# A change to a kernel

A Trainium2 kernel in raw Bass. Each change is traced through the code before it is run; then its result is given, and at the end why.

## The inputs

From the reference program:

~~~python
D_MODEL = 1024
BATCH = 1
SEQ = 256
DEPTH = 2
DEC_BATCH = 8
DEC_SEQ = 1
PAST_LEN = 2048
PAGE_SIZE = 128
D_MIX = D_MODEL
D_CONV = D_MIX // 2
D_LRU = D_MIX - D_CONV
N_LRU_HEADS = 8
LRU_HEAD_DIM = D_LRU // N_LRU_HEADS
SHORT_CONV_W = 3
LRU_CONV_W = 4
LRU_C = 8.0
D_IN = 3 * D_CONV + 2 * D_LRU
N_MEM = 256
N_MEM_HEADS = 4
MEM_HEAD_DIM = D_MODEL // N_MEM_HEADS
D_FF = 2816
N_EXPERTS = 8
TOP_K = 2
D_FF_EXPERT = 1408
N_DENSE = (DEPTH + 1) // 2
N_MOE = DEPTH // 2
EPS = 1e-6
kernel_name = 'hybrid_shortconv_rglru_xattn_moe_step'
~~~

The reference program's inputs, by name, type and shape:

~~~text
x_prompt: float32 [1, 256, 1024]
x_sample: float32 [8, 1, 1024]
state_shortconv: float32 [2, 8, 2, 512]
state_lru_conv: float32 [2, 8, 3, 512]
state_lru_h: float32 [2, 8, 512]
cache_mem_k: float32 [2, 8, 256, 4, 256]
cache_mem_v: float32 [2, 8, 256, 4, 256]
mem_prompt: float32 [1, 256, 1024]
norm_mix: float32 [2, 1024]
w_in: float32 [2, 1024, 2560]
w_short_conv: float32 [2, 3, 512]
w_lru_conv: float32 [2, 4, 512]
b_lru_conv: float32 [2, 512]
w_lru_a: float32 [2, 8, 64, 64]
b_lru_a: float32 [2, 512]
w_lru_x: float32 [2, 8, 64, 64]
b_lru_x: float32 [2, 512]
lru_lambda: float32 [2, 512]
norm_conv_out: float32 [2, 512]
norm_lru_out: float32 [2, 512]
w_mix_out: float32 [2, 1024, 1024]
norm_xattn: float32 [2, 1024]
norm_mem: float32 [2, 1024]
w_q: float32 [2, 1024, 1024]
w_k: float32 [2, 1024, 1024]
w_v: float32 [2, 1024, 1024]
w_o: float32 [2, 1024, 1024]
norm_ffn: float32 [2, 1024]
w_ff_gate: float32 [1, 1024, 2816]
w_ff_up: float32 [1, 1024, 2816]
w_ff_down: float32 [1, 2816, 1024]
w_router: float32 [1, 1024, 8]
w_moe_gate: float32 [1, 8, 1024, 1408]
w_moe_up: float32 [1, 8, 1024, 1408]
w_moe_down: float32 [1, 8, 1408, 1024]
norm_final: float32 [1024]
~~~

## The kernel

This version passes the check below. Parts that the changes do not touch are left out, as marked.

~~~python
import concourse.bass as bass
from concourse import mybir
from contextlib import ExitStack
import numpy as np
D = 1024
KT = D // 128
SEQ, DEC = 256, 8
T = SEQ + DEC
DEPTH = 2
G = 4
NZ = 20
MEM = 256
# ... lines 13 to 15 left out
E, FE = 8, 1408
FET = FE // 128
# ... lines 18 to 20 left out
CW = 2816
DW = 2048
GQ, DQ = 352, 256
TT = ((0, 128), (128, 128), (256, 8))
PAIR_CHUNKS = 24
CACHES = 16
HW = 1536
PH = {"k": (0, 4), "in": (4, 10), "v": (14, 4), "mix": (18, 4), "q": (22, 4), "o": (26, 4)}
LAYER_CHUNKS = 30
FFN_CHUNKS = 30
LAYER0 = (0, LAYER_CHUNKS + FFN_CHUNKS)
# ... lines 32 to 38 stand in the diff
def fills(k):
    return k // RAWS + 1 + (CACHES // RAWS) * sum(k >= LAYER0[l] + PH["o"][0] for l in range(DEPTH))
ZL, ZG, ZC, ZX, ZB = 0, 4, 8, 12, 16
# ... lines 42 to 51 left out
def build(nc, x_in, mem_in, pk_in, dense_in, gu_in, down_in, moe_in, lru_in, router_in, cache_in,
          y_out, k_out, v_out, small_out):
    f32, f32r, bf16, i32, u32 = (mybir.dt.float32, mybir.dt.float32r, mybir.dt.bfloat16,
                                 mybir.dt.int32, mybir.dt.uint32)
    ALU, ACT, AX = mybir.AluOpType, mybir.ActivationFunctionType, mybir.AxisListType
    ctx = ExitStack()
    with ctx:
        def sb(name, shape, dt=f32):
            return ctx.enter_context(nc.sbuf_tensor(name, shape, dt))
        def sem(name):
            return ctx.enter_context(nc.semaphore(name))
        raw = sb("raw", [128, RAWS, CW])
        whi = [sb(f"whi{i}", [128, HW], f32r) for i in range(4)]
        wlo = [sb(f"wlo{i}", [128, HW], f32r) for i in range(4)]
        x = sb("x", [128, KT, T])
        a_hi = sb("a_hi", [128, KT, T], f32r)
        a_lo = sb("a_lo", [128, KT, T], f32r)
        pk = sb("pk", [128, DEPTH, NPK])
        ones = sb("ones", [128, 128])
        ident = sb("ident", [128, 128])
# ... lines 72 to 81 left out
        def at(name, offset, shape, dt=f32):
            size = int(np.prod(shape[1:])) * (2 if dt == bf16 else 4)
            assert offset + size <= AREA * 4, name
            return nc.alloc_sbuf_tensor_at(name, shape, dt, offset=base + offset)
# ... lines 86 to 109 left out
        ht_hi = at("ht_hi", 0, [128, 3, D], f32r)
        ht_lo = at("ht_lo", 12288, [128, 3, D], f32r)
        wr_hi = at("wr_hi", 24576, [128, KT, 128], f32r)
        wr_lo = at("wr_lo", 28672, [128, KT, 128], f32r)
        xg_hi = at("xg_hi", 24576, [128, KT, 256], f32r)
        xg_lo = at("xg_lo", 32768, [128, KT, 256], f32r)
        oh = at("oh", 40960, [128, 3, 256], f32r)
# ... lines 117 to 126 stand in the diff
        lt = at("lt", 34592, [128, 3, E])
        top = at("top", 34688, [128, 3, 8])
        topi = at("topi", 34784, [128, 3, 8], u32)
        topf = at("topf", 34880, [128, 3, 8])
        m1 = at("m1", 34976, [128, 3, E])
        m2 = at("m2", 35072, [128, 3, E])
        msk = at("msk", 35168, [128, 3, E], bf16)
        gt = at("gt", 35232, [128, 3, 4])
        tri = at("tri", 35296, [128, 128], bf16)
# ... lines 136 to 146 stand in the diff
        s_par, s_x, s_mem, s_lruw, s_small, s_kv, s_y, s_rw = (sem(n) for n in (
            "params_in", "x_in", "mem_in", "lru_w_in", "small_out", "kv_out", "y_out", "router_in"))
        consts, dve_c = sem("consts"), sem("dve_chain")
        n_sq, n_ss, n_rt, n_h, n_hi, n_lo = (sem(n) for n in (
            "norm_squares", "norm_sum", "norm_root", "norm_scaled", "norm_hi", "norm_lo"))
        xc_done, gates_mm, gates_act, gate_a, u_w, u_sq = (sem(n) for n in (
            "xc_done", "gates_mm", "gates_act", "lru_a_done", "lru_w_done", "lru_root"))
        gelu_done, sm_done, lruw_zero = sem("gelu_done"), sem("small_ready"), sem("lru_w_zero")
        sc_mm, sc_max, sc_exp, sc_nrm, pt_mm, pt_cp, ov_mm, at_hi, at_lo = (sem(n) for n in (
            "score_mm", "score_max", "score_exp", "probs_ready", "probs_t_mm", "probs_t_ready", "attn_mm",
            "attn_hi", "attn_lo"))
# ... lines 158 to 170 stand in the diff
            "moe_silu", "moe_h", "moe_ht_mm", "moe_ht_hi", "moe_ht_lo", "moe_y_hi", "moe_y_lo", "scatter_mm",
            "scatter_added"))
        class Chain:
            def __init__(self, eng, s):
                self.eng, self.sem, self.n, self.off = eng, s, 0, 0
            def __call__(self, ins):
                ins.then_inc(self.sem, 1)
                self.n += 1
            def wait(self):
# ... lines 180 to 185 stand in the diff
        SPLITS = ["m0", "mix0", "g0", "xattn0", "ffn0", "m1", "mix1", "g1", "xattn1", "ffn1", "fin"]
        def nh_of(name, k):
            return KT * SPLITS.index(name) + k
        def pair_of(name, k):
            return 4 * SPLITS.index(name) + k
# ... lines 191 to 197 left out
        def _(sp):
            def load(src, off, k, width):
                if k >= RAWS:
                    sp.wait_ge(lo_done, off * 2 + (2 * k - 6))
                sp.dma_start(raw[:, k % RAWS, 0:width], src).then_inc(raw_full[k % RAWS], 16)
# ... lines 203 to 248 left out
        def _(pool):
# ... lines 250 to 253 left out
            pool.affine_select(out=ident[:], in_=ident[:], compare_op=ALU.not_equal, fill=1.0, base=0,
                               pattern=[[-1, 128]], channel_multiplier=1).then_inc(consts, 1)
            for l in range(DEPTH):
                L = LAYER0[l]
                if l:
                    pool.wait_ge(pe_done, 2 * L)
                pool.memset(lru_w[:], 0.0).then_inc(lruw_zero, 1)
                pool.wait_ge(lruw_zero, l + 1)
                for m in range(2):
                    for half in range(2):
                        q = slice(64 * half, 64 * half + 64)
                        pool.dma_start(lru_w[q, m, :, q], lru_in[l, m, half]).then_inc(s_lruw, 16)
                pool.wait_ge(evac, L + 4)
                pool.dma_start(k_out[l], kt[:]).then_inc(s_kv, 16)
                pool.wait_ge(evac, L + 12)
                pool.tensor_tensor(z[:, ZC:ZC + G], z[:, ZC:ZC + G], z[:, ZX:ZX + G], ALU.mult).then_inc(cx_done, 1)
                pool.wait_ge(evac, L + 18)
                pool.dma_start(v_out[l], vt[:]).then_inc(s_kv, 16)
                pool.wait_ge(sm_done, l + 1)
                pool.dma_start(small_out[l], sml[:]).then_inc(s_small, 16)
                pool.wait_ge(n_lo, pair_of(f"xattn{l}", 4))
                pool.memset(qm[:], 0.0).then_inc(zeros, 1)
# ... lines 276 to 282 stand in the diff
            pool.iota(iot_i[:], pattern=[[1, 128]], base=0, channel_multiplier=0).then_inc(consts, 1)
            pool.memset(one_b[:], 1.0).then_inc(consts, 1)
            pool.memset(valid[:], 1.0).then_inc(consts, 1)
            pool.wait_ge(consts, 9)
            pool.affine_select(out=valid[:, 2], in_=valid[:, 2], compare_op=ALU.is_gt, fill=0.0, base=DEC,
                               pattern=[[0, E]], channel_multiplier=-1).then_inc(consts, 1)
            pool.affine_select(out=tri[:], in_=one_b[:], compare_op=ALU.is_gt, fill=0.0, base=0,
                               pattern=[[1, 128]], channel_multiplier=-1).then_inc(consts, 1)
        @block.scalar
        def _(act):
            def hi(off, k, s):
# ... lines 294 to 297 left out
                if m >= 4:
                    act.wait_ge(pe_done, off * 2 + (m - 3))
                act.activation(whi[m % 4][:, 0:w], raw[:, k % RAWS, c:c + w], ACT.Copy).then_inc(hi_done, 1)
            def step(off, k, body=None, first=False):
                if not first:
                    hi(off, k + 2, 0)
                if body:
                    body()
                if first:
                    hi(off, k + 2, 0)
                hi(off, k + 2, 1)
# ... lines 309 to 320 left out
            def x_square(k, j, buf):
                def body():
                    act.wait_ge(evac, k + 1)
                    square(buf[:, 2 * j:2 * j + 2], x[:, 2 * j:2 * j + 2])
# ... lines 325 to 342 left out
            for l in range(DEPTH):
# ... lines 344 to 351 left out
                def sigmoids(t0):
                    def body():
                        for t in (t0, t0 + 1):
                            act.wait_ge(gates_mm, G * l + t + 1)
                            act.activation(rg[:, t], ps[:, 4 + 2 * (t % 2), 0:T], ACT.Sigmoid,
                                           bias=P[:, PK["b_a"] + t:PK["b_a"] + t + 1]).then_inc(gates_act, 1)
                            act.activation(ig[:, t], ps[:, 5 + 2 * (t % 2), 0:T], ACT.Sigmoid,
                                           bias=P[:, PK["b_x"] + t:PK["b_x"] + t + 1]).then_inc(gates_act, 1)
# ... lines 360 to 411 left out
                for g in range(2):
                    act.activation(a_hi[:, :, SEQ + 4 * g:SEQ + 4 * g + 4], sample_out(g), ACT.Copy).then_inc(at_hi, 1)
# ... lines 414 to 417 left out
                if l == 0:
                    norm_hi("m1", lambda k: hf[:, k:k + 2, 0:MEM], m_hi)
                    act.wait_ge(n_lo, pair_of("m1", 4))
                    def silu(off, k):
                        def body():
                            act.wait_ge(pe_done, off * 2 + (2 * k + 2))
                            act.wait_ge(evac, off + (k - 1))
                            act.activation(sg[k % 2][:], ps[:, 2 * (k % 2), 0:T], ACT.Silu).then_inc(silu_done, 1)
                        return body
                    with act.Fori(0, 5) as i:
                        for u in range(RAWS):
                            step(i * RAWS, GU0 + u, silu(i * RAWS, GU0 + u))
                    for k in range(GU0 + 20, GU0 + 22):
                        step(0, k, silu(0, k))
# ... lines 432 to 475 stand in the diff
            root("fin", 1.0 / D)
        @block.vector
        def _(dve):
# ... lines 479 to 482 left out
            def lo(off, k, s):
# ... lines 484 to 486 left out
                dve.tensor_tensor(wlo[m % 4][:, 0:w], raw[:, k % RAWS, c:c + w], whi[m % 4][:, 0:w].bitcast(f32),
                                  ALU.subtract).then_inc(lo_done, 1)
# ... lines 489 to 491 left out
            def step(off, k, read, extra=None, first=None, split=True):
                if first:
                    first()
                if split:
                    lo(off, k + 2, 0)
                dve.wait_ge(pe_done, off * 2 + (2 * k + 2))
                read().then_inc(evac, 1)
                if extra:
                    dve.wait_ge(evac, off + (k + 1))
                    extra()
                if split:
                    lo(off, k + 2, 1)
# ... lines 504 to 536 left out
            for k in range(KT):
                ins = dve.tensor_tensor(memn[:, k], memn[:, k], rstd[:, 0:MEM], ALU.mult)
# ... lines 539 to 567 left out
            for i, c in enumerate((-8.0, 8.0)):
                ins = dve.tensor_scalar(nsp[:, :, i, :], spt[:, 2], c, None, ALU.mult)
                chain(ins)
            for l in range(DEPTH):
# ... lines 572 to 677 left out
                for h in range(HEADS):
                    ins = dve.tensor_copy(
# ... lines 680 to 693 left out
                for h in range(HEADS):
# ... lines 695 to 698 left out
                    for t in range(2):
                        ins = dve.tensor_scalar(pr[h % 2][:, t], pr[h % 2][:, t], stat[:, 24 + 2 * h + t:25 + 2 * h + t],
# ... lines 701 to 717 left out
                chain.wait()
                dve.tensor_scalar(ps_s[:], ps_s[:], stat[:, 35:36], None, ALU.mult).then_inc(ss_nrm, 1)
# ... lines 720 to 734 left out
                for g in range(2):
                    c = SEQ + 4 * g
                    dve.tensor_tensor(a_lo[:, :, c:c + 4], sample_out(g), a_hi[:, :, c:c + 4].bitcast(f32),
# ... lines 738 to 743 stand in the diff
                    dve.wait_ge(s_kv, 32)
                    dve.wait_ge(n_lo, pair_of("m1", 4))
                    def gated(off, j, last=False):
# ... lines 747 to 749 left out
                        dve.tensor_tensor(hff[k % 2][:], sg[k % 2][:], ps[:, 2 * (k % 2) + 1, 0:T],
                                          ALU.mult).then_inc(evac, 1)
                        lo(off, k + 2, 1)
                        dve.wait_ge(evac, off + (k + 1))
                        chain(dve.tensor_copy(h_hi[:, off + j, :], hff[k % 2][:]))
                        chain.wait()
                        ins = dve.tensor_tensor(h_lo[:, off + j, :], hff[k % 2][:], h_hi[:, off + j, :].bitcast(f32),
                                                ALU.subtract)
                        if last:
                            ins.then_inc(ff_h, 1)
# ... lines 760 to 763 left out
                    chain.off, chain.n = 0, chain.n + 4 * RAWS
                    gated(0, 20)
                    gated(0, 21, True)
# ... lines 767 to 789 stand in the diff
            chain.wait()
            for i, (c0, w) in enumerate(TT):
                chain(dve.tensor_copy(lt[0:w, i], ps[0:w, 1, i * E:(i + 1) * E]))
            chain.wait()
            for i in range(3):
                chain(dve.max(top[:, i], lt[:, i]))
            chain.wait()
            for i in range(3):
                chain(dve.max_index(topi[:, i], top[:, i], lt[:, i]))
            dve.tensor_tensor(gt[:, :, 0], top[:, :, 1], top[:, :, 0], ALU.subtract).then_inc(g_in, 1)
            chain.wait()
            chain(dve.tensor_copy(topf[:], topi[:]))
            chain.wait()
            numbers = iot[:, 0:E].unsqueeze(1).to_broadcast([128, 3, E])
            for c, m in ((0, m1), (1, m2)):
                chain(dve.tensor_tensor(m[:], numbers, topf[:, :, c:c + 1].to_broadcast([128, 3, E]), ALU.is_equal))
            chain.wait()
            for m in (m1, m2):
# ... lines 808 to 813 stand in the diff
            chain(dve.reciprocal(gt[:, :, 3], gt[:, :, 2]))
            chain.wait()
            chain(dve.tensor_tensor(gt[:, :, 2], gt[:, :, 1], gt[:, :, 3], ALU.mult))
            chain.wait()
# ... lines 818 to 860 stand in the diff
                            dve.wait_ge(m_silu, it * 8 + (4 * e + q + 1))
                            dve.wait_ge(pe_done, off * 2 + (2 * k + 4))
# ... lines 863 to 889 stand in the diff
            def mm3(out, w_hi, w_lo, m_hi_, m_lo_, first, last):
                pe.matmul(out, w_hi, m_hi_, start=first, stop=False)
                pe.matmul(out, w_hi, m_lo_, start=False, stop=False)
                return pe.matmul(out, w_lo, m_hi_, start=False, stop=last)
            def chunk(off, k, body):
                if not isinstance(off, int) or k >= 2:
                    pe.wait_ge(evac, off + (k - 1))
                for s in range(2):
                    pe.wait_ge(lo_done, off * 2 + (2 * k + s + 1))
                    body(k, s).then_inc(pe_done, 1)
# ... lines 900 to 908 left out
            def proj(m_h, m_l, w):
                def body(k, s):
                    for i in range(KT):
                        last = slab(k, s, i, m_h, m_l, w)
                    return last
# ... lines 914 to 960 left out
            for l in range(DEPTH):
# ... lines 962 to 1069 left out
                pe.matmul(ps[0:8, 7, 0:8], ident[:, 0:8], ident[:, 0:8], start=True, stop=True).then_inc(so_mm, 1)
# ... lines 1071 to 1076 left out
                pe.wait_ge(at_lo, 6 * l + 6)
# ... lines 1078 to 1082 left out
                if l == 0:
                    first_chunk(GU0, "ffn0", a_hi, a_lo, T)
                    chunks(GU0 + 1, 20, by_a)
                    chunk(0, GU0 + 21, by_a)
                    pe.wait_ge(ff_h, 1)
                    for j in range(8):
# ... lines 1089 to 1115 stand in the diff
                    pe.matmul(ps[:, 2, i * E:(i + 1) * E], tri[:] if j == i else one_b[:], msk[:, j],
                              start=j == 0, stop=j == i)
# ... lines 1118 to 1210 stand in the diff
                sum_pair("fin", sq, j)
def kernel(**inputs):
    import concourse.bacc as bacc
# ... lines 1214 to 1230 left out
    for l in range(DEPTH):
        B, C, X, XL, GA = np.split(a["w_in"][l], 5, axis=1)
# ... lines 1233 to 1241 left out
        packs.append(np.concatenate([q.reshape(128, -1) for q in p], axis=1))
    gate, up = (rows(a[k][0], KT).reshape(128, KT, FFT, 128) for k in ("w_ff_gate", "w_ff_up"))
    gu = np.stack([gate, up], axis=0).transpose(3, 1, 0, 2, 4).reshape(FFT, 128, DW)
    down = rows(a["w_ff_down"][0], FFT).reshape(128, FFT, KT, 128).transpose(2, 0, 1, 3).reshape(KT, 128, CW)
# ... lines 1246 to 1252 stand in the diff
    vc = a["cache_mem_v"].reshape(DEPTH, DEC, MT, 128, D).transpose(0, 1, 3, 2, 4).reshape(DEPTH, DEC, 128, DW)
    ins = dict(x_in=x_in, mem_in=mem_in, pk_in=np.stack(packs, axis=1), dense_in=np.stack(layers), gu_in=gu,
               down_in=down, moe_in=moe, lru_in=lru, router_in=router, cache_in=np.concatenate([kc, vc], axis=1))
    outs = dict(y_out=(128, KT, T), k_out=(DEPTH, 128, KT, MEM), v_out=(DEPTH, 128, MT, D),
                small_out=(DEPTH, 128, G, NOC))
    nc = bacc.Bacc("TRN2", target_bir_lowering=False, num_devices=1)
    ins = {f"{k}_dram": c(v) for k, v in ins.items()}
# ... lines 1260 to 1267 left out
    def part(name, n):
# ... lines 1269 to 1273 left out
~~~

## The check

Each version is built for the chip and then run in the instruction-level simulator with its race detector on. The run must end, and the outputs must be finite and agree with the reference within bounds. A version can fail by a data race, a semaphore race, a deadlock, NaN or inf, wrong values, a read of memory that it has not written, or a refusal by the build. The simulator fills memory that was never written with NaN and refuses most reads of bytes that still belong to an earlier tile. The race detector takes semaphore waits and drains, with what follows from them, as order. Queue order serves between TensorE's matmuls and transposes, except in the row-tile case below; on another engine it does not order a compute instruction's write after an earlier compute instruction's read, whatever the distance. It also counts as data races, when nothing orders them, two engines on one PSUM bank and 32-partition quadrant, reads included; two matmuls from different row tiles of one tiling mode into one bank and quadrant; and two Pool instructions in which different Q7 cores both read or both write the same 16 partitions, the cores being counted from each operand's start partition. A wait on an engine's compute instruction covers its earlier compute instructions. Most reads of SBUF or PSUM bytes last written under another tensor's name are refused, padding included.

## Change 1, to the kernel above

~~~diff
--- before.py
+++ after.py
@@ -32,7 +32,7 @@
 GU0, DOWN0 = LAYER_CHUNKS, LAYER_CHUNKS + 22
 MOE0 = LAYER0[1] + LAYER_CHUNKS
 def halves(k):
-    if k >= MOE0 and (k - MOE0) % 12 >= 8:
+    if k >= MOE0 and (k - MOE0) % PAIR_CHUNKS >= 16:
         return (0, 6 * DQ), (6 * DQ, 5 * DQ)
     w = (CW if k >= MOE0 or DOWN0 <= k < LAYER0[1] else DW) // 2
     return (0, w), (w, w)
@@ -117,10 +117,8 @@
         oht = at("oht", 44032, [128, 2, T], f32r)
         sgm = at("sgm", 46144, [128, 2, GQ])
         hm = at("hm", 48960, [128, FE])
-        hx_hi = at("hx_hi", 54592, [128, FET, 128], f32r)
-        hx_lo = at("hx_lo", 60224, [128, FET, 128], f32r)
-        y_hi = at("y_hi", 65856, [128, 2, D], f32r)
-        y_lo = at("y_lo", 74048, [128, 2, D], f32r)
+        hx_hi, hx_lo = ([at(f"{nm}{e}", 54592 + 5632 * (2 * e + part), [128, FET, 128], f32r) for e in range(2)]
+                        for part, nm in enumerate(("hx_hi", "hx_lo")))
         lg = at("lg", 32768, [128, T])
         rw = at("rw", 33824, [128, KT, E])
         iot_i = at("iot_i", 34080, [128, 128], i32)
@@ -136,11 +134,11 @@
         one_b = at("one_b", 35552, [128, 128], bf16)
         cnt = at("cnt", 35808, [128, 8])
         valid = at("valid", 35840, [128, 3, E])
-        iot = at("iot", 82240, [128, 128])
-        comb = at("comb", 82752, [128, 3, E])
-        rk = at("rk", 82848, [128, 3, E])
-        cnt_i = at("cnt_i", 82944, [128, 8], i32)
-        gs = at("gs", 82976, [128, 2])
+        iot = at("iot", 79488, [128, 128])
+        comb = at("comb", 80000, [128, 3, E + 2])
+        rk = at("rk", 80128, [128, 3, 4, E])
+        cnt_i = at("cnt_i", 80512, [128, 8], i32)
+        gs = at("gs", 80544, [128, 2])
         ps = ctx.enter_context(nc.psum_tensor("ps", [128, 8, 512], f32))
         raw_full = [sem(f"raw_full{i}") for i in range(RAWS)]
         hi_done, lo_done, pe_done, evac = sem("hi_done"), sem("lo_done"), sem("pe_done"), sem("evac")
@@ -158,13 +156,14 @@
         q_ready, qm_ready, ss_mm, ss_max, ss_exp, ss_nrm, st_mm, st_cp, so_mm, so_cp, sot_mm = (sem(n) for n in (
             "q_ready", "qm_ready", "s_score_mm", "s_score_max", "s_score_exp", "s_probs_ready", "s_probs_t_mm",
             "s_probs_t_ready", "s_attn_mm", "s_attn_copied", "s_attn_t_mm"))
+        comb_ready = sem("combine_weights")
         cache_used, zeros, cx_done = sem("cache_used"), sem("masks_zeroed"), sem("short_conv_input")
         silu_done, ff_h = sem("silu_done"), sem("ff_h_ready")
         tk_mm, tk_cp, wr_ready, lg_mm, lg_cp, lt_mm, rk_in, rk_mm, route = (sem(n) for n in (
             "tok_major_mm", "tok_major_copied", "router_split", "logits_mm", "logits_copied", "logits_t_mm",
             "rank_in", "rank_mm", "routed"))
-        tk_cl, g_in, g_exp, sp_in, sp_exp, ya_done, gs_cp = (sem(n) for n in (
-            "tok_major_copied_lo", "gate_diff", "gate_exp", "softplus_in", "softplus_exp", "ya_ready", "slot_gate_ready"))
+        g_in, g_exp, sp_in, sp_exp, ya_done, gs_cp = (sem(n) for n in (
+            "gate_diff", "gate_exp", "softplus_in", "softplus_exp", "ya_ready", "slot_gate_ready"))
         oh_ready, ga_mm, ga_hi, ga_lo, oht_mm, oht_cp, gs_mm = (sem(n) for n in (
             "onehot_ready", "gather_mm", "gather_hi", "gather_lo", "onehot_t_mm", "onehot_t_ready", "slot_gate_mm"))
         m_silu, m_h, hx_mm, hx_h, hx_l, y_h, y_l, scat_mm, scat_add = (sem(n) for n in (
@@ -180,6 +179,8 @@
                 self.eng.wait_ge(self.sem, self.n + self.off)
         NORMS = ["mem", "mix0", "co0", "lo0", "xattn0", "ffn0", "mix1", "co1", "lo1", "xattn1", "ffn1", "fin"]
         order = {name: i for i, name in enumerate(NORMS)}
+        def y_part(buf, e, q):
+            return buf[:, 4 * e + q, 0:DQ]
         def sample_out(g):
             return ps[:, 4:6, :].rearrange("p a (k c) -> p (a k) c", c=128)[:, :, 4 * g:4 * g + 100:33]
         block = ctx.enter_context(nc.Block())
@@ -276,7 +277,7 @@
                 pool.memset(ptm[:], 0.0).then_inc(zeros, 1)
             pool.wait_ge(s_small, 16 * DEPTH)
             pool.wait_ge(s_kv, 32 * DEPTH)
-            pool.wait_ge(n_lo, pair_of("ffn1", 4))
+            pool.wait_ge(at_lo, 6 * DEPTH)
             pool.dma_start(rw[:], router_in).then_inc(s_rw, 16)
             pool.memset(wr_hi[:].bitcast(f32), 0.0).then_inc(consts, 1)
             pool.memset(wr_lo[:].bitcast(f32), 0.0).then_inc(consts, 1)
@@ -432,44 +433,57 @@
                     for j in range(8):
                         step(0, DOWN0 + j, x_square(DOWN0 + j, j // 2, sq_d) if j % 2 else None)
             for i in range(6):
-                act.wait_ge(tk_mm, 2 * i + 1)
                 t, half = i // 2, i % 2
                 w = TT[t][1]
-                act.activation(ht_hi[0:w, t, half * 512:half * 512 + 512], ps[0:w, 4 + 2 * (i % 2), :],
-                               ACT.Copy).then_inc(tk_cp, 1)
-            act.wait_ge(g_in, 1)
-            act.activation(gt[:, :, 1], gt[:, :, 0], ACT.Exp).then_inc(g_exp, 1)
+                for part, dst in enumerate((ht_hi, ht_lo)):
+                    act.wait_ge(tk_mm, 2 * i + part + 1)
+                    act.activation(dst[0:w, t, half * 512:half * 512 + 512], ps[0:w, 4 + 2 * (i % 2) + part, :],
+                                   ACT.Copy).then_inc(tk_cp, 1)
+                if i == 3:
+                    act.wait_ge(g_in, 1)
+                    act.activation(gt[:, :, 1], gt[:, :, 0], ACT.Exp).then_inc(g_exp, 1)
+            def gather_hi(n):
+                for g in range(4):
+                    act.wait_ge(ga_mm, n * 8 + (2 * g + 1))
+                    act.activation(xg_hi[:, 2 * g:2 * g + 2, :], ps[:, 4 + 2 * (g % 2), :].rearrange(
+                        "p (a c) -> p a c", a=2), ACT.Copy).then_inc(ga_hi, 1)
+            gather_hi(0)
             act.wait_ge(route, 1)
             rounds = act.value_load(cnt_i[0:1, 0:1], min_val=1, max_val=3)
             with act.Fori(0, rounds) as r:
                 with act.Fori(0, 4) as p:
                     it = r * 4 + p
                     off = r * 96 + p * 24
-                    for g in range(4):
-                        act.wait_ge(ga_mm, it * 8 + (2 * g + 1))
-                        act.activation(xg_hi[:, 2 * g:2 * g + 2, :], ps[:, 4 + 2 * (g % 2), :].rearrange(
-                            "p (a c) -> p a c", a=2), ACT.Copy).then_inc(ga_hi, 1)
-                    for e in range(2):
-                        for q in range(4):
-                            k = MOE0 + 12 * e + 2 * q
-                            def silu_q():
-                                act.wait_ge(pe_done, off * 2 + (2 * k + 2))
-                                act.wait_ge(evac, off + (MOE0 + 12 * e + 2 * q - 2))
-                                act.activation(sgm[:, q % 2], ps[:, k % 4, 0:GQ], ACT.Silu).then_inc(m_silu, 1)
-                            step(off, k, silu_q)
-                            step(off, k + 1)
+                    def hidden_hi(e):
                         for b in range(3):
                             w = 512 if b < 2 else 384
                             act.wait_ge(hx_mm, it * 6 + (3 * e + b + 1))
-                            act.activation(hx_hi[:, 4 * b:4 * b + w // 128].rearrange("p a c -> p (a c)"),
+                            act.activation(hx_hi[e][:, 4 * b:4 * b + w // 128].rearrange("p a c -> p (a c)"),
                                            ps[:, 4 + b, 0:w], ACT.Copy).then_inc(hx_h, 1)
+                    for e in range(2):
                         for q in range(4):
-                            k = MOE0 + 12 * e + 8 + q
-                            def y_part():
+                            k = MOE0 + 8 * e + 2 * q
+                            def silu_q():
                                 act.wait_ge(pe_done, off * 2 + (2 * k + 2))
-                                act.activation(y_hi[:, e, q * DQ:(q + 1) * DQ], ps[:, k % 4, 0:DQ], ACT.Copy,
+                                act.wait_ge(evac, off + (k - 2))
+                                act.activation(sgm[:, q % 2], ps[:, k % 4, 0:GQ], ACT.Silu).then_inc(m_silu, 1)
+                                if e and q == 0:
+                                    hidden_hi(0)
+                            step(off, k, silu_q)
+                            step(off, k + 1)
+                    for e in range(2):
+                        for q in range(4):
+                            k = MOE0 + 16 + 4 * e + q
+                            def scaled_hi():
+                                act.wait_ge(pe_done, off * 2 + (2 * k + 2))
+                                if e == 0 and q == 0:
+                                    act.wait_ge(gs_cp, it + 1)
+                                act.activation(y_part(a_hi, e, q), ps[:, k % 4, 0:DQ], ACT.Copy,
                                                scale=gs[:, e:e + 1]).then_inc(y_h, 1)
-                            step(off, k, y_part)
+                                if e == 0 and q == 0:
+                                    hidden_hi(1)
+                            step(off, k, scaled_hi)
+                    gather_hi(it + 1)
             act.wait_ge(scat_add, rounds * 32 + 1)
             for j in range(4):
                 square(sq[:, 2 * j:2 * j + 2], x[:, 2 * j:2 * j + 2])
@@ -738,6 +752,17 @@
                                       ALU.subtract).then_inc(at_lo, 1)
                 for j in range(4):
                     step(0, L + 26 + j, lambda: add_x(L + 26 + j, j))
+                    if l and j == 2:
+                        dve.wait_ge(consts, 11)
+                        dve.wait_ge(s_rw, 16)
+                        chain(dve.memset(ht_hi[:, 2].bitcast(f32), 0.0))
+                        chain(dve.memset(ht_lo[:, 2].bitcast(f32), 0.0))
+                        chain(dve.tensor_copy(wr_hi[:, :, 0:E], rw[:]))
+                        chain(dve.tensor_copy(iot[:], iot_i[:]))
+                        chain.wait()
+                        dve.tensor_tensor(wr_lo[:, :, 0:E], rw[:], wr_hi[:, :, 0:E].bitcast(f32),
+                                          ALU.subtract).then_inc(wr_ready, 1)
+                        dve.memset(lt[:], 0.0).then_inc(scat_add, 1)
                 norm(f"ffn{l}", "g_ffn", l)
                 if l == 0:
                     mem_operand(1)
@@ -767,23 +792,7 @@
                     for j in range(8):
                         k = DOWN0 + j
                         step(0, k, lambda: dve.tensor_tensor(x[:, j, :], x[:, j, :], ps[:, 2 * (k % 2), 0:T], ALU.add))
-            dve.wait_ge(consts, 11)
-            dve.wait_ge(s_rw, 16)
-            dve.wait_ge(n_lo, pair_of("ffn1", 4))
-            chain(dve.memset(ht_hi[:, 2].bitcast(f32), 0.0))
-            chain(dve.memset(ht_lo[:, 2].bitcast(f32), 0.0))
-            chain(dve.tensor_copy(wr_hi[:, :, 0:E], rw[:]))
-            chain.wait()
-            dve.tensor_tensor(wr_lo[:, :, 0:E], rw[:], wr_hi[:, :, 0:E].bitcast(f32), ALU.subtract).then_inc(wr_ready, 1)
-            chain(dve.tensor_copy(iot[:], iot_i[:]))
-            dve.memset(lt[:], 0.0).then_inc(scat_add, 1)
             dve.wait_ge(scat_add, 1)
-            for i in range(6):
-                dve.wait_ge(tk_mm, 2 * i + 2)
-                t, half = i // 2, i % 2
-                w = TT[t][1]
-                dve.tensor_copy(ht_lo[0:w, t, half * 512:half * 512 + 512], ps[0:w, 5 + 2 * (i % 2), :])\
-                   .then_inc(tk_cl, 1)
             dve.wait_ge(lg_mm, 1)
             dve.tensor_copy(lg[0:E], ps[0:E, 0, 0:T]).then_inc(lg_cp, 1)
             dve.wait_ge(lt_mm, 1)
@@ -808,6 +817,33 @@
                 chain(dve.tensor_tensor(m[:], m[:], valid[:], ALU.mult))
             chain.wait()
             dve.tensor_tensor(msk[:], m1[:], m2[:], ALU.add).then_inc(rk_in, 1)
+            dve.wait_ge(rk_mm, 1)
+            chain(dve.scalar_tensor_tensor(out=rk[:, :, 3], in0=ps[:, 2, 0:3 * E].rearrange("p (i e) -> p i e", i=3),
+                                           scalar=1.0, in1=msk[:], op0=ALU.add, op1=ALU.mult))
+            chain.wait()
+            chain(dve.tensor_reduce(cnt[:, 0:1], ps[:, 3, 0:E], AX.X, ALU.max))
+            for r in range(4):
+                chain(dve.tensor_scalar(rk[:, :, r], rk[:, :, 3], -1.0 - 128 * r, None, ALU.add))
+            chain.wait()
+            rks = rk[:].rearrange("p i r e -> p i (r e)")
+            def one_hots(n):
+                for i in range(3):
+                    for e in range(2):
+                        c = slice(2 * n + e, 2 * n + e + 1) if isinstance(n, int) else bass.ds(n * 2 + e, 1)
+                        ins = dve.tensor_scalar(oh[:, i, 128 * e:128 * e + 128], iot[:], rks[:, i, c], None,
+                                                ALU.is_equal)
+                ins.then_inc(oh_ready, 1)
+            def gather_lo(n):
+                for g in range(4):
+                    dve.wait_ge(ga_mm, n * 8 + (2 * g + 2))
+                    dve.tensor_copy(xg_lo[:, 2 * g:2 * g + 2, :],
+                                    ps[:, 5 + 2 * (g % 2), :].rearrange("p (a c) -> p a c", a=2)).then_inc(ga_lo, 1)
+            one_hots(0)
+            chain(dve.tensor_scalar(cnt[:, 1:2], cnt[:, 0:1], 128.5, 1.0, ALU.is_gt, ALU.add))
+            chain(dve.tensor_scalar(cnt[:, 2:3], cnt[:, 0:1], 256.5, None, ALU.is_gt))
+            chain.wait()
+            dve.tensor_tensor(cnt_i[:, 0:1], cnt[:, 1:2], cnt[:, 2:3], ALU.add).then_inc(route, 1)
+            gather_lo(0)
             dve.wait_ge(g_exp, 1)
             chain(dve.tensor_scalar(gt[:, :, 2], gt[:, :, 1], 1.0, None, ALU.add))
             chain.wait()
@@ -818,43 +854,26 @@
             chain(dve.tensor_tensor(m1[:], m1[:], gt[:, :, 3:4].to_broadcast([128, 3, E]), ALU.mult))
             chain(dve.tensor_tensor(m2[:], m2[:], gt[:, :, 2:3].to_broadcast([128, 3, E]), ALU.mult))
             chain.wait()
-            chain(dve.tensor_tensor(comb[:], m1[:], m2[:], ALU.add))
-            dve.wait_ge(rk_mm, 1)
-            chain(dve.scalar_tensor_tensor(out=rk[:], in0=ps[:, 2, 0:3 * E].rearrange("p (i e) -> p i e", i=3),
-                                           scalar=1.0, in1=msk[:], op0=ALU.add, op1=ALU.mult))
-            chain.wait()
-            chain(dve.tensor_scalar(rk[:], rk[:], -1.0, None, ALU.add))
-            chain(dve.tensor_reduce(cnt[:, 0:1], ps[:, 3, 0:E], AX.X, ALU.max))
-            chain.wait()
-            chain(dve.tensor_scalar(cnt[:, 1:2], cnt[:, 0:1], 128.5, 1.0, ALU.is_gt, ALU.add))
-            chain(dve.tensor_scalar(cnt[:, 2:3], cnt[:, 0:1], 256.5, None, ALU.is_gt))
-            chain.wait()
-            dve.tensor_tensor(cnt_i[:, 0:1], cnt[:, 1:2], cnt[:, 2:3], ALU.add).then_inc(route, 1)
+            chain(dve.tensor_tensor(comb[:, :, 0:E], m1[:], m2[:], ALU.add))
+            chain.wait()
+            dve.tensor_copy(comb[:, :, E:E + 2], comb[:, :, 0:2]).then_inc(comb_ready, 1)
             dve.wait_ge(route, 1)
             rounds = dve.value_load(cnt_i[0:1, 0:1], min_val=1, max_val=3)
             with dve.Fori(0, rounds) as r:
                 with dve.Fori(0, 4) as p:
                     it = r * 4 + p
                     off = r * 96 + p * 24
-                    for i in range(3):
-                        for e in range(2):
-                            ins = dve.tensor_scalar(oh[:, i, 128 * e:128 * e + 128], iot[:],
-                                                    rk[:, i, bass.ds(p * 2 + e, 1)], None, ALU.is_equal)
-                    ins.then_inc(oh_ready, 1)
-                    for g in range(4):
-                        dve.wait_ge(ga_mm, it * 8 + (2 * g + 2))
-                        dve.tensor_copy(xg_lo[:, 2 * g:2 * g + 2, :],
-                                        ps[:, 5 + 2 * (g % 2), :].rearrange("p (a c) -> p a c", a=2)).then_inc(ga_lo, 1)
-                    for e in range(2):
-                        dve.wait_ge(oht_mm, it * 2 + (e + 1))
-                        dve.tensor_copy(oht[:, e], ps[:, 6 + e, 0:T]).then_inc(oht_cp, 1)
-                    dve.wait_ge(gs_mm, it + 1)
-                    for e in range(2):
-                        ins = dve.tensor_copy(gs[:, e:e + 1], ps[:, 4, bass.ds(p * 2 + (E * e + e), 1)])
-                    ins.then_inc(gs_cp, 1)
+                    def hidden_lo(e):
+                        for b in range(3):
+                            w = 512 if b < 2 else 384
+                            dve.wait_ge(hx_h, it * 6 + (3 * e + b + 1))
+                            dve.tensor_tensor(hx_lo[e][:, 4 * b:4 * b + w // 128].rearrange("p a c -> p (a c)"),
+                                              ps[:, 4 + b, 0:w],
+                                              hx_hi[e][:, 4 * b:4 * b + w // 128].rearrange("p a c -> p (a c)")
+                                              .bitcast(f32), ALU.subtract).then_inc(hx_l, 1)
                     for e in range(2):
                         for q in range(4):
-                            k = MOE0 + 12 * e + 2 * q
+                            k = MOE0 + 8 * e + 2 * q
                             lo(off, k + 2, 0)
                             lo(off, k + 2, 1)
                             lo(off, k + 3, 0)
@@ -863,27 +882,33 @@
                             dve.tensor_tensor(hm[:, q * GQ:(q + 1) * GQ], sgm[:, q % 2], ps[:, (k + 1) % 4, 0:GQ],
                                               ALU.mult).then_inc(evac, 2)
                             lo(off, k + 3, 1)
-                        for b in range(3):
-                            w = 512 if b < 2 else 384
-                            dve.wait_ge(hx_h, it * 6 + (3 * e + b + 1))
-                            dve.tensor_tensor(hx_lo[:, 4 * b:4 * b + w // 128].rearrange("p a c -> p (a c)"),
-                                              ps[:, 4 + b, 0:w],
-                                              hx_hi[:, 4 * b:4 * b + w // 128].rearrange("p a c -> p (a c)").bitcast(f32),
-                                              ALU.subtract).then_inc(hx_l, 1)
+                            if e == 0 and q == 0:
+                                for u in range(2):
+                                    dve.wait_ge(oht_mm, it * 2 + (u + 1))
+                                    dve.tensor_copy(oht[:, u], ps[:, 6 + u, 0:T]).then_inc(oht_cp, 1)
+                                dve.wait_ge(gs_mm, it + 1)
+                                for u in range(2):
+                                    ins = dve.tensor_copy(gs[:, u:u + 1],
+                                                          ps[:, 4, bass.ds(p * 2 + ((E + 2) * u + u), 1)])
+                                ins.then_inc(gs_cp, 1)
+                                one_hots(it + 1)
+                            if e and q == 0:
+                                hidden_lo(0)
+                    for e in range(2):
                         for q in range(4):
-                            k = MOE0 + 12 * e + 8 + q
+                            k = MOE0 + 16 + 4 * e + q
                             lo(off, k + 2, 0)
                             dve.wait_ge(y_h, it * 8 + (4 * e + q + 1))
-                            dve.scalar_tensor_tensor(out=y_lo[:, e, q * DQ:(q + 1) * DQ], in0=ps[:, k % 4, 0:DQ],
-                                                     scalar=gs[:, e:e + 1],
-                                                     in1=y_hi[:, e, q * DQ:(q + 1) * DQ].bitcast(f32),
+                            dve.scalar_tensor_tensor(out=y_part(a_lo, e, q), in0=ps[:, k % 4, 0:DQ],
+                                                     scalar=gs[:, e:e + 1], in1=y_part(a_hi, e, q).bitcast(f32),
                                                      op0=ALU.mult, op1=ALU.subtract).then_inc(evac, 1)
                             lo(off, k + 2, 1)
+                            if e == 0 and q == 0:
+                                hidden_lo(1)
+                    gather_lo(it + 1)
                     for f in range(KT):
                         dve.wait_ge(scat_mm, it * 8 + (f + 1))
                         dve.tensor_tensor(x[:, f], x[:, f], ps[:, 4 + f % 4, 0:T], ALU.add).then_inc(scat_add, 1)
-                dve.tensor_scalar(iot[:], iot[:], 128.0, None, ALU.add).then_inc(route, 1)
-                dve.wait_ge(route, r + 2)
             norm("fin", "g_fin", 0)
         @block.tensor
         def _(pe):
@@ -1089,27 +1114,32 @@
                         chunk(0, DOWN0 + j, down)
                         if j in (2, 4, 6):
                             sum_pair("mix1", sq_d, j // 2 - 1)
-            pe.wait_ge(n_lo, pair_of("ffn1", 4))
-            for i in range(6):
+            pe.wait_ge(wr_ready, 1)
+            pe.wait_ge(evac, MOE0)
+            for i in range(KT):
+                if i % 2 == 0:
+                    pe.wait_ge(n_lo, pair_of("ffn1", i // 2 + 1))
+                last = mm3(ps[:, 0, 0:T], wr_hi[:, i], wr_lo[:, i], a_hi[:, i], a_lo[:, i], i == 0, i == KT - 1)
+            last.then_inc(lg_mm, 1)
+            def token_major(i):
                 t, half = i // 2, i % 2
                 c0, w = TT[t]
                 if i >= 2:
-                    pe.wait_ge(tk_cp, i - 1)
-                    pe.wait_ge(tk_cl, i - 1)
+                    pe.wait_ge(tk_cp, 2 * i - 2)
+                else:
+                    pe.wait_ge(n_rt, order["ffn1"] + 1)
                 for part, src in enumerate((a_hi, a_lo)):
                     for f in range(4):
                         last = pe.transpose(ps[0:w, 4 + 2 * (i % 2) + part, f * 128:f * 128 + 128],
                                             src[:, 4 * half + f, c0:c0 + w].bitcast(f32), ident[:])
                     last.then_inc(tk_mm, 1)
-            pe.wait_ge(wr_ready, 1)
-            pe.wait_ge(evac, MOE0)
-            for i in range(KT):
-                last = mm3(ps[:, 0, 0:T], wr_hi[:, i], wr_lo[:, i], a_hi[:, i], a_lo[:, i], i == 0, i == KT - 1)
-            last.then_inc(lg_mm, 1)
+            token_major(0)
             pe.wait_ge(lg_cp, 1)
             for i, (c0, w) in enumerate(TT):
                 last = pe.transpose(ps[0:w, 1, i * E:(i + 1) * E], lg[0:E, c0:c0 + w], ident[0:E, 0:E])
             last.then_inc(lt_mm, 1)
+            for i in range(1, 4):
+                token_major(i)
             pe.wait_ge(rk_in, 1)
             for i in range(3):
                 for j in range(i + 1):
@@ -1118,93 +1148,104 @@
             for j in range(3):
                 last = pe.matmul(ps[:, 3, 0:E], one_b[:], msk[:, j], start=j == 0, stop=j == 2)
             last.then_inc(rk_mm, 1)
-            pe.wait_ge(tk_cp, 6)
-            pe.wait_ge(tk_cl, 6)
+            token_major(4)
+            token_major(5)
+            pe.wait_ge(tk_cp, 12)
+            ohf = oh[:].bitcast(f32)
+            def gather(n):
+                pe.wait_ge(oh_ready, n + 1)
+                for g in range(4):
+                    if g >= 2:
+                        pe.wait_ge(ga_hi, n * 4 + (g - 1))
+                        pe.wait_ge(ga_lo, n * 4 + (g - 1))
+                    for part, src in enumerate((ht_hi, ht_lo)):
+                        for a in range(2):
+                            f = 2 * g + a
+                            for i in range(3):
+                                last = pe.matmul(ps[:, 4 + 2 * (g % 2) + part, a * 256:a * 256 + 256],
+                                                 src[:, i, f * 128:f * 128 + 128], oh[:, i, :],
+                                                 start=i == 0, stop=i == 2)
+                        last.then_inc(ga_mm, 1)
+            gather(0)
             pe.wait_ge(route, 1)
             rounds = pe.value_load(cnt_i[0:1, 0:1], min_val=1, max_val=3)
-            ohf = oh[:].bitcast(f32)
             with pe.Fori(0, rounds) as r:
                 with pe.Fori(0, 4) as p:
                     it = r * 4 + p
                     off = r * 96 + p * 24
-                    pe.wait_ge(oh_ready, it + 1)
-                    pe.wait_ge(scat_add, it * 8 + 1)
-                    for g in range(4):
-                        if g >= 2:
-                            pe.wait_ge(ga_hi, it * 4 + (g - 1))
-                            pe.wait_ge(ga_lo, it * 4 + (g - 1))
-                        for part, src in enumerate((ht_hi, ht_lo)):
-                            for a in range(2):
-                                f = 2 * g + a
-                                for i in range(3):
-                                    last = pe.matmul(ps[:, 4 + 2 * (g % 2) + part, a * 256:a * 256 + 256],
-                                                     src[:, i, f * 128:f * 128 + 128], oh[:, i, :],
-                                                     start=i == 0, stop=i == 2)
-                            last.then_inc(ga_mm, 1)
-                    pe.wait_ge(ga_hi, it * 4 + 4)
-                    pe.wait_ge(ga_lo, it * 4 + 4)
-                    for e in range(2):
-                        for i in range(3):
-                            last = pe.transpose(ps[:, 6 + e, i * 128:i * 128 + 128], ohf[:, i, 128 * e:128 * e + 128],
-                                                ident[:])
-                        last.then_inc(oht_mm, 1)
-                    for e in range(2):
-                        for i in range(3):
-                            last = pe.matmul(ps[:, 4, E * e:E * e + E], ohf[:, i, 128 * e:128 * e + 128], comb[:, i],
-                                             start=i == 0, stop=i == 2)
-                    last.then_inc(gs_mm, 1)
-                    def expert_chunk(k, body):
+                    def expert_chunk(k, body, e):
                         pe.wait_ge(evac, off + (k - 3))
                         for s in range(2):
                             pe.wait_ge(lo_done, off * 2 + (2 * k + s + 1))
-                            body(k, s).then_inc(pe_done, 1)
-                    for e in range(2):
-                        def gate_up(k, s):
-                            h = (2 * k + s) % 4
-                            for i in range(4 * s, 4 * s + 4):
-                                w = slice((i - 4 * s) * GQ, (i - 4 * s + 1) * GQ)
-                                t = slice(128 * e, 128 * e + 128)
-                                last = mm3(ps[:, k % 4, 0:GQ], xg_hi[:, i, t], xg_lo[:, i, t], whi[h][:, w],
-                                           wlo[h][:, w], i == 0, i == KT - 1)
-                            return last
-                        def down_q(k, s):
-                            h = (2 * k + s) % 4
-                            for i in range(6 * s, 6 + 5 * s):
-                                w = slice((i - 6 * s) * DQ, (i - 6 * s + 1) * DQ)
-                                last = mm3(ps[:, k % 4, 0:DQ], hx_hi[:, i], hx_lo[:, i], whi[h][:, w],
-                                           wlo[h][:, w], i == 0, i == FET - 1)
-                            return last
-                        def turn(b):
-                            if e:
-                                pe.wait_ge(hx_l, it * 6 + (b + 1))
+                            body(k, s, e).then_inc(pe_done, 1)
+                    def gate_up(k, s, e):
+                        h = (2 * k + s) % 4
+                        t = slice(128 * e, 128 * e + 128)
+                        for i in range(4 * s, 4 * s + 4):
+                            w = slice((i - 4 * s) * GQ, (i - 4 * s + 1) * GQ)
+                            last = mm3(ps[:, k % 4, 0:GQ], xg_hi[:, i, t], xg_lo[:, i, t], whi[h][:, w],
+                                       wlo[h][:, w], i == 0, i == KT - 1)
+                        return last
+                    def down_q(k, s, e):
+                        h = (2 * k + s) % 4
+                        for i in range(6 * s, 6 + 5 * s):
+                            w = slice((i - 6 * s) * DQ, (i - 6 * s + 1) * DQ)
+                            last = mm3(ps[:, k % 4, 0:DQ], hx_hi[e][:, i], hx_lo[e][:, i], whi[h][:, w],
+                                       wlo[h][:, w], i == 0, i == FET - 1)
+                        return last
+                    def turn(e):
+                        if e:
+                            pe.wait_ge(hx_l, it * 6 + 3)
+                        else:
+                            pe.wait_ge(gs_cp, it + 1)
+                            pe.wait_ge(oht_cp, it * 2 + 2)
+                        pe.wait_ge(evac, off + (MOE0 + 8 * e + 8))
+                        for b in range(3):
                             for a in range(4 if b < 2 else 3):
                                 f = 4 * b + a
                                 last = pe.transpose(ps[:, 4 + b, a * 128:a * 128 + 128], hm[:, f * 128:f * 128 + 128],
                                                     ident[:])
                             last.then_inc(hx_mm, 1)
-                        K = MOE0 + 12 * e
-                        for c in range(7):
-                            expert_chunk(K + c, gate_up)
-                        if e == 0:
-                            pe.wait_ge(gs_cp, it + 1)
-                            pe.wait_ge(oht_cp, it * 2 + 2)
-                        pe.wait_ge(evac, off + (K + 4))
-                        turn(0)
-                        expert_chunk(K + 7, gate_up)
-                        pe.wait_ge(evac, off + (K + 6))
-                        turn(1)
-                        pe.wait_ge(evac, off + (K + 8))
-                        turn(2)
+                    pe.wait_ge(ga_hi, it * 4 + 4)
+                    pe.wait_ge(ga_lo, it * 4 + 4)
+                    for e in range(2):
+                        for c in range(8):
+                            expert_chunk(MOE0 + 8 * e + c, gate_up, e)
+                            if e == 0 and c == 0:
+                                pe.wait_ge(comb_ready, 1)
+                                pe.wait_ge(scat_add, it * 8 + 1)
+                                for u in range(2):
+                                    for i in range(3):
+                                        last = pe.transpose(ps[:, 6 + u, i * 128:i * 128 + 128],
+                                                            ohf[:, i, 128 * u:128 * u + 128], ident[:])
+                                    last.then_inc(oht_mm, 1)
+                                for u in range(2):
+                                    for i in range(3):
+                                        last = pe.matmul(ps[:, 4, (E + 2) * u:(E + 2) * u + E + 2],
+                                                         ohf[:, i, 128 * u:128 * u + 128], comb[:, i],
+                                                         start=i == 0, stop=i == 2)
+                                last.then_inc(gs_mm, 1)
+                            if e and c == 0:
+                                turn(0)
+                    for e in range(2):
                         pe.wait_ge(hx_l, it * 6 + (3 * e + 3))
-                        for c in range(8, 12):
-                            expert_chunk(K + c, down_q)
+                        for c in range(4):
+                            expert_chunk(MOE0 + 16 + 4 * e + c, down_q, e)
+                            if e == 0 and c == 0:
+                                turn(1)
+                    gather(it + 1)
                     pe.wait_ge(evac, off + (MOE0 + 24))
                     for f in range(KT):
-                        if f >= 4:
+                        if f < 4:
+                            if f % 2 == 0:
+                                pe.wait_ge(ga_hi, it * 4 + (7 + f // 2))
+                                pe.wait_ge(ga_lo, it * 4 + (7 + f // 2))
+                        else:
                             pe.wait_ge(scat_add, it * 8 + (f - 2))
+                        w = slice((f % 2) * 128, (f % 2) * 128 + 128)
                         for e in range(2):
-                            for part, y in enumerate((y_hi, y_lo)):
-                                last = pe.matmul(ps[:, 4 + f % 4, 0:T], y[:, e, f * 128:f * 128 + 128], oht[:, e],
+                            for part, y in enumerate((a_hi, a_lo)):
+                                last = pe.matmul(ps[:, 4 + f % 4, 0:T], y_part(y, e, f // 2)[:, w], oht[:, e],
                                                  start=e == 0 and part == 0, stop=e == 1 and part == 1)
                         last.then_inc(scat_mm, 1)
             for j in range(4):
@@ -1246,7 +1287,8 @@
     mg, mu = (rows(a[k][0], KT).reshape(E, 128, KT, 4, GQ).transpose(0, 3, 1, 2, 4).reshape(E, 4, 1, 128, CW)
               for k in ("w_moe_gate", "w_moe_up"))
     md = rows(a["w_moe_down"][0], FET).reshape(E, 128, FET, 4, DQ).transpose(0, 3, 1, 2, 4).reshape(E, 4, 128, CW)
-    moe = np.concatenate([np.concatenate([mg, mu], axis=2).reshape(E, 8, 128, CW), md], axis=1).reshape(E * 12, 128, CW)
+    moe = np.concatenate([np.concatenate([mg, mu], axis=2).reshape(E // 2, 16, 128, CW),
+                          md.reshape(E // 2, 8, 128, CW)], axis=1).reshape(E * 12, 128, CW)
     lru = np.stack([a["w_lru_a"], a["w_lru_x"]], axis=1).reshape(DEPTH, 2, G, 2, 64, 64).transpose(0, 1, 3, 4, 2, 5)
     router = rows(a["w_router"][0], KT)
     kc = a["cache_mem_k"].reshape(DEPTH, DEC, MEM, KT, 128).transpose(0, 1, 4, 3, 2).reshape(DEPTH, DEC, 128, DW)
~~~

### Trace

1. Hunks in order.
- `halves`: the 11-slab split moves to positions 16..23 of each 24-chunk pair.
- Areas: `hx_hi`/`hx_lo` become per-expert; `y_hi`/`y_lo` go; `iot`, `comb`, `rk`, `cnt_i`, `gs` move to 79488 and up; `comb` gets E+2 columns, `rk` four copies.
- Semaphores: `comb_ready` is added, `tk_cl` removed. `y_part` views `a_hi`/`a_lo`.
- Pool: the router load waits on `at_lo` 12 instead of `n_lo`.
- Scalar: it copies both token-major parts, runs Exp after i=3, and calls `gather_hi(0)` before the loop and `gather_hi(it + 1)` at its tail.
- Vector: router setup moves into the layer-1 output steps. `one_hots(0)`, the count and `gather_lo(0)` now precede the gate arithmetic. The loop is reordered.
- Tensor: logits come first, token-major transposes are interleaved, `gather(0)` is hoisted, and the pair body becomes gate/up, gate/up, down, down.
- Host: `moe` is packed by pair.

2. Chunk order. The host reshape gives 16 gate/up chunks then 8 down chunks per pair. `halves` uses modulo 24 and >= 16; the code uses `MOE0 + 8 * e + c` and `MOE0 + 16 + 4 * e + c`. For pair 0, e=1, c=3 that is MOE0+23, expert 1's last down quarter. These agree.

3. New addresses. One `hx` tensor is 11*128*4 = 5632 bytes. The four start at 54592, 60224, 65856, 71488 and end at 77120, below `iot` at 79488. `iot` ends at 80000. `comb` is 3*10*4 = 120 bytes, ending 80120 below 80128. `rk` is 3*4*8*4 = 384 bytes, ending at 80512. `cnt_i` ends at 80544, where `gs` starts. No overlap among these.

4. Rank copies. `one_hots(n)` reads columns 2n and 2n+1 of 32. The longest run has it=11 and calls `one_hots(12)`, columns 24 and 25: in bounds. Copy r subtracts 1+128r, so the removed `iot` increment is replaced. In the gate read, p=3 and u=1 give 6+11 = 17, expert 7 in the second block that starts at 10. In bounds and written.

5. Token-major copies. Transposes i=0,1 use banks 4..7. For i>=2 the wait is `tk_cp >= 2 * i - 2`: i=2 needs 2, both parts of i=0. `pe.wait_ge(tk_cp, 12)` covers all before `gather(0)`. The scalar queue performs Exp between i=3 and i=4, so `tk_cp` 12 also covers Exp. Could Exp's wait close a cycle? `g_in` needs `lt_mm`, which needs `lg_cp`, with only `token_major(0)` before it; transposes 1..3 precede nothing that Exp's producer needs. No cycle.

6. Which buffers lie under the hoisted gather? `xg_hi` spans 24576..32768 and replaces `wr_hi`/`wr_lo`; their last readers are logits matmuls issued before the gather, and ACT waits `ga_mm`. That closes. `xg_lo` spans 32768 to 32768+8*256*4 = 40960. Inside it lie `lg`, `rw`, `iot_i`, `lt`, `top`, `topi`, `topf`, `m1` at 34976, `m2` at 35072, `msk`, `gt` at 35232, `tri`, `one_b`, `cnt` at 35808 and `valid`. Before the change the gather ran only after all these were finished. Now `gather_lo(0)` stands before `dve.wait_ge(g_exp, 1)` and the gate arithmetic.

7. Write by write. Each g of `gather_lo` covers 2*256*4 = 2048 bytes. g=0 writes 32768..34816. Are the old readers done? `lg` was read by PE transposes before the gather. `top` was read by the subtraction carrying `g_in`, which Exp waits for, and `tk_cp` 12 carries that to PE and then `ga_mm`. `rw` is covered by `wr_ready`, which PE awaits. The max operations are chained. g=0 closes.

8. g=1 writes 34816..36864, thus `gt`, `m1`, `m2` and `cnt`. The preceding vector lines are `chain.wait()`, then
`dve.tensor_tensor(cnt_i[:, 0:1], cnt[:, 1:2], cnt[:, 2:3], ALU.add).then_inc(route, 1)`, then `gather_lo(0)`.
The add reads bytes 35812..35820. The copy for g=1 waits only for `ga_mm >= 4`. Does that imply the add finished? PE's `gather(0)` waits for `oh_ready` 1, incremented by `one_hots(0)`, before the add. For g=0 and g=1 PE waits for no `ga_lo`. PE's `wait_ge(route, 1)` stands after `gather(0)`, and vector's own `route` wait stands after the gate arithmetic. No chain wait intervenes. The write over `cnt` therefore has no order after the add's read except the vector queue, and the check does not accept that for a write after a read, whatever the distance. This is a data race on SBUF.

9. What follows. The next vector compute line after the gather is
`chain(dve.tensor_scalar(gt[:, :, 2], gt[:, :, 1], 1.0, None, ALU.add))`.
`gt[:, :, 1]` begins at 35236 and was overwritten by the g=1 copy; Exp finished earlier, by step 5. So the read finds gathered low parts, under another tensor's name. The products over `m1` and `m2` read gathered data too. Their stores damage `xg_lo` rows that the tensor engine uses in the first `gate_up`, whose wait `ga_lo` 4 precedes those stores and so does not order them. The region is broken on every schedule.

10. Could placement rescue it? `cnt`, `gt`, `m1` and `m2` keep their offsets; only `comb`, `rk`, `cnt_i` and `iot` moved. `at` adds one common base. The overlap stands.

11. Loop tail. `gather(it + 1)` reuses banks 4..7 after the down matmuls; `hx_l` of both experts is awaited. Scatter f=0 writes bank 4 after `ga_hi` and `ga_lo` reach it*4+7, f=2 after 8. The next transposes into banks 6 and 7 wait for `scat_add` it*8+1, which for it=1 is 9: one initial and eight adds. These close. `oht` is rewritten after `oht_mm`, issued after the previous scatter.

12. Early router setup. The writes to `ht_hi[:, 2]`, `ht_lo[:, 2]` and `rw` now happen in layer 1's output phase over areas whose attention tensors are left out; that placement cannot be settled. The `wr_lo` subtraction follows `chain.wait()`, so its operands are ordered.

13. Ranking. The first fault met in printed code is the g=1 gather copy over `cnt`, a write after a read with no semaphore path. The read of `gt` under `xg_lo` data comes after it in the same queue and would fail as a foreign read. The forecast is a failure, reported first as a data race, with refusal of the `gt` read the nearest alternative.

Verdict before the run: it fails with a data race (chance of passing: 3 in 100).

### Result

The version read memory that it had not written, or went out of bounds.

~~~text
RuntimeError: Attempt to read data for sbuf tensor gt_104 (id: 84) accessed memory that's potentially conflicting with
  - xg_lo_85 (line 85, 
~~~

## Trying a fix

Steps 8 and 9 found it: the message's `gt` read conflicts with `xg_lo`, written by the early `gather_lo(0)`; its tail is cut. That gather must follow the last `m1`/`m2` reads. Same unguarded write-after-read: `rk[:, :, 3]` is overwritten at r=3 beside three readers; a chain wait is added there.

~~~diff
--- before.py
+++ after.py
@@ -824,4 +824,6 @@
             chain(dve.tensor_reduce(cnt[:, 0:1], ps[:, 3, 0:E], AX.X, ALU.max))
             for r in range(4):
+                if r == 3:
+                    chain.wait()
                 chain(dve.tensor_scalar(rk[:, :, r], rk[:, :, 3], -1.0 - 128 * r, None, ALU.add))
             chain.wait()
@@ -844,5 +846,4 @@
             chain.wait()
             dve.tensor_tensor(cnt_i[:, 0:1], cnt[:, 1:2], cnt[:, 2:3], ALU.add).then_inc(route, 1)
-            gather_lo(0)
             dve.wait_ge(g_exp, 1)
             chain(dve.tensor_scalar(gt[:, :, 2], gt[:, :, 1], 1.0, None, ALU.add))
@@ -858,4 +859,5 @@
             chain.wait()
             dve.tensor_copy(comb[:, :, E:E + 2], comb[:, :, 0:2]).then_inc(comb_ready, 1)
+            gather_lo(0)
             dve.wait_ge(route, 1)
             rounds = dve.value_load(cnt_i[0:1, 0:1], min_val=1, max_val=3)
~~~

The `chain.wait()` before the `comb_ready` copy covers the gate arithmetic and the earlier `cnt` add, so `gather_lo(0)` overwrites only finished tensors. No cycle forms: Exp waits for `g_in` and token-major parts, both before `gather(0)`, while the gather's third group simply awaits `ga_lo` 1. The wait at r=3 separates the last `rk` write from its readers. The main remaining risk is the early router setup over attention areas in left-out lines, which a later race report could expose. Chance of passing: 77 in 100.

The patched version passed the check.

The run confirms that the read of `gt` is no longer refused; the patched version was not run on a chip. The move cures the fault but puts `gather_lo(0)` behind the gate arithmetic; `gather(0)` and `gather_hi(0)` stay hoisted. The r=3 wait rests on the check's rule and the printed loop: the in-place write follows three reads of `rk[:, :, 3]` with only queue order between them. The message did not mention `rk`.

## Why change 1 failed

The deciding rule comes from the check: most reads of SBUF or PSUM bytes last written under another tensor's name are refused. In the kernel before the change the gate arithmetic came before `route`, and every gather after it, so `gt`, `m1`, `m2` and `cnt` were finished with before `xg_lo` was written. A chip would be harmed as well: by the addresses in the code, the gate weights would be formed from gathered low parts, and the later stores would damage `xg_lo` (not run).

The trace in hindsight. Step 13 went wrong: "reported first as a data race". Step 9 had already found the refused read, true on every schedule. Step 13 placed the `cnt` overwrite above it because that copy comes earlier in the queue, assuming without support that a missing order would be reported before a refused read. The `cnt` pair is an ordering fault, while `gt` is certain to hold `xg_lo` bytes when read. The r=3 write over `rk[:, :, 3]` comes earlier in the same queue and has no wait after its three readers. Step 4 checked only the values and the bounds of those copies.

Step 8's missing order does follow from the code, but the run stopped with no report of it, so it is not shown by a run. The patched version does not have it: the `chain.wait()` ahead of the `comb_ready` copy waits on chain instructions issued after the `cnt_i` add, and so covers that add before `gather_lo(0)`.

Step 9's addresses hold on recount; so do the sums in steps 3, 7 and 11. Step 10 is wrong in saying that only `comb`, `rk`, `cnt_i` and `iot` moved: `gs` moved too, from 82976 to 80544, as step 1 lists; its conclusion about the overlap stands.

To carry over. When a write into an overlaid area is hoisted, list every tensor at those bytes and find its last read in the new order. If one comes after the write, weigh that certain foreign read beside a write-after-read that lacks a wait.
